# Transformer trunk with attention, convolution, dense FFN and eight routed experts

A Trainium2 kernel in Tile, and a series of changes to it. Each change is traced through the code, then its result is given.

The kernel keeps the residual `xt` in SBUF as two blocks of 128 tokens and alternates an attention and convolution phase with a mixer, which is dense in even layers and routed over eight experts in odd ones. `Stream` loads weights through nine `raw` buffers and splits all but the `CMP_L` ones into a high and a low part in four `wh`/`wl` buffers; `mm3` multiplies with three matmuls per product. For each expert, `moe_in` forms gate and up products in `bank_a` and `bank_b`, `moe_out` accumulates the down product over seven chunks in `acc` tiles, and `combine` adds the gated result back to `xt`. The closures in `beside`, `spread` and `side` place small pieces of work between the matmuls. Dependencies between tiles and the slot counts of each tag order the engines, and a final loop treats slots beyond 128 of an overfull expert.

## The inputs

The reference program's inputs, by name, type and shape:

~~~text
x: float32 [1, 256, 1024]
positions: int32 [1, 256]
attn_norm_g: float32 [2, 1024]
ffn_norm_g: float32 [2, 1024]
w_in: float32 [2, 1024, 2328]
w_out: float32 [2, 1024, 1024]
q_norm_g: float32 [2, 64]
k_norm_g: float32 [2, 3, 64]
cmp_pos_k: float32 [2, 32, 64]
cmp_w1_k: float32 [2, 2048, 128]
cmp_w2_k: float32 [2, 128, 64]
cmp_pos_v: float32 [2, 32, 64]
cmp_w1_v: float32 [2, 2048, 128]
cmp_w2_v: float32 [2, 128, 64]
conv_w: float32 [2, 31, 512]
conv_b: float32 [2, 512]
conv_ln_g: float32 [2, 512]
conv_ln_b: float32 [2, 512]
ffn_w_gate: float32 [1, 1024, 3584]
ffn_w_up: float32 [1, 1024, 3584]
ffn_w_down: float32 [1, 3584, 1024]
moe_router: float32 [1, 1024, 8]
moe_w_gate: float32 [1, 8, 1024, 3584]
moe_w_up: float32 [1, 8, 1024, 3584]
moe_w_down: float32 [1, 8, 3584, 1024]
~~~

## The kernel

This version passes the check below. Parts that the changes do not touch are left out, as marked.

~~~python
import math
from contextlib import ExitStack
import numpy as np
import concourse.bass as bass
import concourse.tile as tile
from concourse import mybir
from concourse.bass import ds
from concourse._compat import with_exitstack
F32 = mybir.dt.float32
F32R = mybir.dt.float32r
I32 = mybir.dt.int32
BF16 = mybir.dt.bfloat16
AF = mybir.ActivationFunctionType
ALU = mybir.AluOpType
AX = mybir.AxisListType
PSUM = bass.MemoryType.PSUM
P = 128
D = 1024
S = 256
NB = 2
DK = 8
HEADS = 8
KV = 2
G = 4
HD = 64
NCMP = 15
CMP_LEN = 32
CONV_K = 31
FF = 3584
NE = 8
EPS = 1e-6
BIG = 1e30
HUGE = 3e38
INV_FREQ = (np.float32(500000.0) ** (np.float32(-2.0) * np.arange(8, dtype=np.float32)
                                     / np.float32(16.0))).astype(np.float32)
TWO_PI_HI = 6.28125
TWO_PI_MID = 1.93500518798828125e-3
TWO_PI_LO = 3.0199159819e-7
MAGIC = 12582912.0
TINY = 1.1754943508222875e-38
RAW = 9
WB = 4
CMP_L = 16
NDT = (17, 16)
NPT = (0, 0)
SEQ = """
# ... lines 47 to 55 left out
BOUNDS = {("attn", 0): "ooooozyoomxohahmhmqhmhuhhth", ("ffn", 0): "oooozyooooaxmhhqhmhuhmhhht",
          ("attn", 1): "ooooozsrooxoamltqk"}
T2 = 8
def sub_ap(t, offset, ap):
    return bass.AP(tensor=t.tensor, offset=t.offset + offset, ap=ap)
@with_exitstack
def trunk(ctx: ExitStack, tc: tile.TileContext, x, positions, attn_norm_g, ffn_norm_g, w_in, w_out,
# ... lines 63 to 66 left out
    DEPTH = w_in.shape[0]
    const = ctx.enter_context(tc.tile_pool(name="const", bufs=1))
    par = ctx.enter_context(tc.tile_pool(name="par", bufs=1))
    rawp = ctx.enter_context(tc.tile_pool(name="rawp", bufs=RAW))
    wp = ctx.enter_context(tc.tile_pool(name="wp", bufs=WB))
    keep = ctx.enter_context(tc.tile_pool(name="keep", bufs=1))
    act2 = ctx.enter_context(tc.tile_pool(name="act2", bufs=2))
    nsm = ctx.enter_context(tc.tile_pool(name="nsm", bufs=2))
    pa = ctx.enter_context(tc.tile_pool(name="pa", bufs=2, space=PSUM))
    pb = ctx.enter_context(tc.tile_pool(name="pb", bufs=2, space=PSUM))
    pacc = ctx.enter_context(tc.tile_pool(name="pacc", bufs=2, space=PSUM))
    manual = ExitStack()
    manual.enter_context(tc.manual_schedule())
    def bank_a(name="ma"):
        return pa.tile([P, 512], F32, name=name, tag="ma")
    def bank_b(name="mb"):
        return pb.tile([P, 512], F32, name=name, tag="mb")
    def acc_bank(name="acc"):
        return pacc.tile([P, 2, 512], F32, name=name, tag="acc")
    def w_rows(w, k0, nk, c0, ncol):
        return w[k0 * P:(k0 + nk) * P, c0:c0 + ncol].rearrange("(k p) c -> p k c", p=P)
# ... lines 88 to 90 left out
        def conv_in(pair):
            return [(w_rows(w, 0, DK, 1304 + part * 512 + pair * 256, 256), DK, 256) for part in range(2)]
        def rows(c0):
            return [(w_rows(w, kk * 4, 4, c0, 512), 4, 512) for kk in range(2)]
# ... lines 95 to 101 left out
    def mix_items(wg, wu, wd, fc):
        its = []
        for w in (wg, wu):
            its += [(w_rows(w, kk * 4, 4, fc * 512, 512), 4, 512) for kk in range(2)]
        return its
    def down_items(wd, fc):
        return [(w_rows(wd, fc * 4 + kk * 2, 2, 0, D), 2, D) for kk in range(2)]
    def down_first(layer, left, fc):
        return layer % 2 == 1 and left == 0 and fc == 6
# ... lines 111 to 126 left out
    class Stream:
        def __init__(self):
            self.raws, self.parts, self.loaded, self.freed, self.split = {}, [], 0, 0, 0
            self.order = [[n for n, it in enumerate(items) if it[1] != CMP_L], [n for n, it in enumerate(items) if it[1] == CMP_L]]
        def load(self):
            while self.loaded < len(items) and self.loaded - self.freed < RAW:
                src, na, nn = items[self.loaded]
                r = rawp.tile([P, 2048], F32, name="raw").rearrange("p (a n) -> p a n", a=na)
# ... lines 135 to 141 left out
        def free(self, n):
            del self.raws[n]
            self.freed += 1
        def whole(self):
            n = self.order[1].pop(0)
            return n, self.raws[n]
        def convert(self, upto):
            while self.split < min(upto, 2 * len(self.order[0])):
# ... lines 150 to 156 left out
                h = wp.tile([P, per, nn], F32R, name="wh", tag="wh")
                lo = wp.tile([P, per, nn], F32R, name="wl", tag="wl")
# ... lines 159 to 164 left out
        def take(self, ahead=WB):
            if not self.parts:
                self.convert(self.split + 1)
            g, h, lo = self.parts.pop(0)
            self.convert(g + ahead)
            return h, lo
        def more(self, n=1):
            self.convert(self.split + n)
        def take_group(self, n):
            return [self.take(WB - j) for j in range(n)]
    stream = Stream()
    side = []
    def run_side(n=1):
        for _ in range(min(n, len(side))):
            side.pop(0)()
    xt = keep.tile([P, NB, D], F32, name="xt")
    nc.sync.dma_start(xt[:, 0], x[0, :P])
    def bcast_row(name, src_ap, off, n, eng, tag=None):
        t = par.tile([P, n], F32, name=name, tag=tag or name)
        eng.dma_start(t, sub_ap(src_ap, off, [[0, P], [1, n]]))
        return t
    pos_i = const.tile([P, NB], I32, name="pos_i")
    nc.scalar.dma_start(pos_i, positions.rearrange("o (b p) -> p (o b)", p=P))
    posc_i = const.tile([NCMP, 1], I32, name="posc_i")
# ... lines 189 to 193 left out
    jp = const.tile([P, P], F32, name="jp")
    nc.gpsimd.iota(jp, pattern=[[1, P]], base=0, channel_multiplier=-1,
                   allow_small_or_imprecise_dtypes=True)
    iot = const.tile([P, P], F32, name="iot")
    nc.gpsimd.iota(iot, pattern=[[1, P]], base=0, channel_multiplier=0,
                   allow_small_or_imprecise_dtypes=True)
    cend = const.tile([P, NB, 16], F32, name="cend")
    nc.gpsimd.iota(cend, pattern=[[-P, NB], [16, 16]], base=31, channel_multiplier=-1,
                   allow_small_or_imprecise_dtypes=True)
    hq = const.tile([P, HEADS], F32, name="hq")
    nc.gpsimd.iota(hq, pattern=[[-16, HEADS]], base=0, channel_multiplier=1,
                   allow_small_or_imprecise_dtypes=True)
    ltm = const.tile([P, NE, NE], F32, name="ltm")
    nc.gpsimd.iota(ltm, pattern=[[1, NE], [-1, NE]], base=0, channel_multiplier=0,
                   allow_small_or_imprecise_dtypes=True)
    nhalf = const.tile([P, 2 * HEADS], F32, name="nhalf")
    nc.vector.memset(nhalf, -0.5)
    ones = const.tile([P, P], F32, name="ones")
    nc.vector.memset(ones, 1.0)
    ident = const.tile([P, P], F32, name="ident")
    nc.vector.tensor_scalar(ident, jp, 0.0, None, op0=ALU.is_equal)
    upper = const.tile([P, P], F32, name="upper")
    nc.vector.tensor_scalar(upper, jp, 0.0, None, op0=ALU.is_gt)
    def rsqrt_mean(dst, ss, n):
        w = ss.shape[-1]
        p = ss.shape[0]
        nc.vector.tensor_scalar(dst, ss, 1.0 / n, EPS, op0=ALU.mult, op1=ALU.add)
        nc.gpsimd.tensor_tensor(dst, dst, nhalf[:p, :w], op=ALU.pow)
    def evac_split(hi, lo, src):
        nc.scalar.copy(hi, src)
        nc.vector.tensor_tensor(lo, src, hi.bitcast(F32), op=ALU.subtract)
    def mm3(dst, ah, al, bh, bl, start, stop, skip=False):
        nc.tensor.matmul(dst, ah, bh, start=start, stop=False, skip_group_check=skip)
        nc.tensor.matmul(dst, ah, bl, start=False, stop=False, skip_group_check=skip)
        nc.tensor.matmul(dst, al, bh, start=False, stop=stop, skip_group_check=skip)
    def act_pair(name):
        h = act2.tile([P, DK, S], F32R, name=name + "H", tag="actH")
        lo = act2.tile([P, DK, S], F32R, name=name + "L", tag="actL")
        return h, lo
    def transpose_split(src, hi, lo, bank):
        pt = bank("pt").rearrange("p (k t) -> p k t", k=4)
        for k in range(4):
            nc.tensor.transpose(pt[:, k], src[:, k * P:(k + 1) * P], ident)
        evac_split(hi, lo, pt)
    class Norm:
        def __init__(self, g, hi, lo, res=None):
            self.g, self.hi, self.lo, self.res = g, hi, lo, res
            self.ss = nsm.tile([P, NB, 2], F32, name="ss")
            self.rs = nsm.tile([P, NB], F32, name="rs")
            self.xn = {}
        def add(self, b):
            for n in range(2):
                ns = slice(n * 512, (n + 1) * 512)
                nc.vector.tensor_tensor(xt[:, b, ns], xt[:, b, ns], self.res[b][:, n], op=ALU.add)
        def square(self, b):
            for n in range(2):
                junk = nsm.tile([P, 512], BF16, name="junk", bufs=1)
# ... lines 251 to 254 left out
            rsqrt_mean(rs, rs, D)
        def scale(self, b):
            if self.res:
                self.add(b)
            self.square(b)
        def mul(self, b):
            t = self.xn[b] = nsm.tile([P, D], F32, name="xn")
            for n in range(2):
                ns = slice(n * 512, (n + 1) * 512)
                nc.vector.scalar_tensor_tensor(t[:, ns], xt[:, b, ns], self.rs[:, b:b + 1], self.g[:, ns],
                                               op0=ALU.mult, op1=ALU.mult)
        def tr(self, b, banks):
            t = self.xn.get(b, xt[:, b])
            for n in range(2):
                ks, bs = slice(n * 4, n * 4 + 4), slice(b * P, (b + 1) * P)
                transpose_split(t[:, n * 512:(n + 1) * 512], self.hi[:, ks, bs], self.lo[:, ks, bs],
                                banks[n])
        def turn(self, b, banks):
            self.mul(b)
            self.tr(b, banks)
    def boundary(key, nrm, tails, heads, banks, **more):
        ops = dict(o=lambda: tails.pop(0)(), h=lambda: heads.pop(0)(), m=stream.more,
                   z=lambda: nrm.scale(0), y=lambda: nrm.mul(0), x=lambda: nrm.tr(0, banks),
                   a=lambda: nrm.add(1), q=lambda: nrm.square(1), u=lambda: nrm.mul(1), t=lambda: nrm.tr(1, banks),
                   **more)
        for c in BOUNDS[key]:
            ops[c]()
# ... lines 282 to 297 left out
    def load_w2(layer):
        w2[layer] = par.tile([P, 2, HD], F32, name="w2" + str(layer), tag="w2")
        for i, t in enumerate((cmp_w2_k, cmp_w2_v)):
            nc.sync.dma_start(w2[layer][:, i], t[layer])
    invf = const.tile([P, 8], F32, name="invf")
    for j in range(8):
        nc.vector.memset(invf[:, j:j + 1], float(INV_FREQ[j]))
    def rope_angles(name, n, cols, posi):
        posf = const.tile([n, cols], F32, name=name + "f")
        nc.vector.tensor_copy(posf, posi)
        ang = const.tile([n, cols, 8], F32, name=name + "a")
        for c in range(cols):
            nc.vector.tensor_scalar(ang[:, c], invf[:n], posf[:, c:c + 1], None, op0=ALU.mult)
        k = const.tile([n, cols, 8], F32, name=name + "k")
# ... lines 312 to 317 left out
        ca = const.tile([n, cols, 8], F32, name=name + "c")
# ... lines 319 to 321 left out
    def rope_tables():
        def table(n, cols, name, ca, ang):
            cs = const.tile([n, cols, 2, 8], F32, name=name + "cs")
            sn = const.tile([n, cols, 2, 8], F32, name=name + "sn")
# ... lines 326 to 332 left out
    def setup_masks():
        cmask = const.tile([P, P], F32R, name="cmask")
        nc.vector.tensor_scalar(cmask, upper, BIG, None, op0=ALU.mult)
        later["identR"] = const.tile([P, P], F32R, name="identR")
        nc.vector.tensor_copy(later["identR"], ident)
        swapm = const.tile([P, P], F32, name="swapm")
        nc.vector.tensor_tensor(swapm, jp, jp, op=ALU.mult)
        nc.vector.tensor_scalar(swapm, swapm, 4096.0, None, op0=ALU.is_equal)
        cmpm = const.tile([P, NB, 16], F32, name="cmpm")
        nc.vector.tensor_scalar(cmpm, cend, 0.0, BIG, op0=ALU.is_gt, op1=ALU.mult)
        nc.vector.memset(cmpm[:, :, NCMP:], BIG)
        cvalid = const.tile([P, NB], F32, name="cvalid")
        nc.vector.tensor_scalar(cvalid, cend[:, :, 0], 0.0, None, op0=ALU.is_le)
        hm = const.tile([P, HEADS], F32, name="hm")
        hm2 = const.tile([P, HEADS], F32, name="hm2")
# ... lines 348 to 352 left out
    def setup_q(layer):
        nc.vector.tensor_scalar(qg[layer], qg[layer], -0.125, None, op0=ALU.mult)
    def setup_layer(layer):
        n = str(layer)
        cw[layer] = par.tile([P, 4, 34], F32, name="cw" + n, tag="cw")
        cw5[layer] = par.tile([P, 4, 34], F32, name="cw5" + n, tag="cw5")
# ... lines 359 to 363 left out
        wgH[layer] = par.tile([P, DK, 24], F32R, name="wgH" + n, tag="wgH")
        wgL[layer] = par.tile([P, DK, 24], F32R, name="wgL" + n, tag="wgL")
        evac_split(wgH[layer], wgL[layer], wgt[layer])
        posT[layer] = par.tile([P, 2, 16], F32, name="posT" + n, tag="posT")
# ... lines 368 to 374 left out
    def rope(sm, v, cs, sn):
        n, h = v.shape[0], v.shape[1]
        t1 = sm.tile([P, HEADS, 16], F32, name="rope1", bufs=1)[:n, :h]
        t2 = sm.tile([P, HEADS, 16], F32, name="rope2", bufs=1)[:n, :h]
# ... lines 379 to 385 left out
    for layer in range(DEPTH):
        phase = ExitStack()
        act = phase.enter_context(tc.tile_pool(name="attn", bufs=1))
        sm = phase.enter_context(tc.tile_pool(name="attn_sm", bufs=2))
        def t2k(shape, name, dtype=F32):
            return sm.tile(shape, dtype, name=name, tag="t2k", bufs=T2)
# ... lines 392 to 395 left out
        hT, hTL = nrm.hi, nrm.lo
        def token_mm(dst, w, b, k):
            mm3(dst, hT[:, k, b * P:(b + 1) * P], hTL[:, k, b * P:(b + 1) * P], w[0], w[1], k == 0, k == DK - 1)
        if layer == 0:
# ... lines 400 to 431 left out
        qT = act2.tile([P, HEADS, S], F32R, name="qT", tag="actH")
        qss = [sm.tile([P, HEADS], F32, name="qss") for _ in range(NB)]
        qn, qst = {}, {}
        def q_square(b):
            sq = t2k([P, HEADS, HD], "qsq")
            nc.scalar.activation(sq.rearrange("p h d -> p (h d)"), pq[b], AF.Square)
            nc.vector.tensor_reduce(qss[b], sq, AX.X, ALU.add)
            rsqrt_mean(qss[b], qss[b], HD)
        def q_rope(b):
            qn[b] = t2k([P, HEADS, HD], "qn")
            nc.vector.tensor_tensor(qn[b], pq[b].rearrange("p (h d) -> p h d", h=HEADS),
                                    qg[layer][:, None, :].to_broadcast([P, HEADS, HD]), op=ALU.mult)
            rope(sm, qn[b], cos_t[:, b], sin_t[:, b])
# ... lines 445 to 455 left out
        def q_turn(b, half):
            pt = bank_b("pqT").rearrange("p (g t) -> p g t", g=G)
            src = qst[b, half].bitcast(F32)
            for g in range(G):
                nc.tensor.transpose(pt[:, g], src[:, g].rearrange("p a d -> p (a d)"), ident)
            nc.scalar.copy(qT[:, half * G:half * G + G, b * P:(b + 1) * P], pt)
# ... lines 462 to 474 left out
        hpad = act.tile([P, 4, S + CONV_K - 1], F32, name="hpad")
        nc.gpsimd.memset(hpad[:, :, :CONV_K - 1], 0.0)
        cv = nsm.tile([P, D], F32, name="cv", tag="xn").rearrange("p (c t) -> p c t", c=4)
        cvg = nsm.tile([P, D], F32, name="cvg", tag="xn").rearrange("p (c t) -> p c t", c=4)
# ... lines 479 to 493 left out
        def tap_g(c, j, first):
# ... lines 495 to 497 left out
            else:
                tap = sm.tile([P, S], F32, name="tap", bufs=3)
# ... lines 500 to 502 left out
        def tap_p(pair, j, first, last):
# ... lines 504 to 506 left out
            dg = sm.tile([P, 2, P], F32, name="dg", tag="tap", bufs=3)
# ... lines 508 to 521 left out
        def some(lst, n):
            for _ in range(n):
                for pair in sorted(ready):
                    if lst[pair]:
                        lst[pair].pop(0)()
                        break
# ... lines 528 to 533 left out
        def kv_proj(k):
            w = stream.take()
            for b in range(NB):
                token_mm(pk[b], w, b, k)
        kss = [sm.tile([P, 4], F32, name="kss") for _ in range(NB)]
        kT = act2.tile([P, 2, 2, KV, S], F32R, name="kT", tag="actL")
        v_sb = act.tile([P, NB, 2, P], F32, name="v_sb")
        kns, kst = {}, {}
        def k_square(b):
            sq = t2k([P, 2, P], "ksq")
            nc.scalar.activation(sq, pkh[b][:, :, 0].rearrange("p s h d -> p s (h d)"), AF.Square)
            nc.vector.tensor_reduce(kss[b], sq.rearrange("p s (h d) -> p (s h) d", h=KV), AX.X, ALU.add)
            rsqrt_mean(kss[b], kss[b], HD)
        def k_rope(b):
            kn = kns[b] = t2k([P, 4, HD], "kn")
            nc.vector.tensor_tensor(kn.rearrange("p (s h) d -> p s h d", s=2), pkh[b][:, :, 0],
                                    kg[layer][:, 1:3, None, :].to_broadcast([P, 2, KV, HD]), op=ALU.mult)
            nc.scalar.copy(v_sb[:, b], pkh[b][:, :, 1].rearrange("p s h d -> p s (h d)"))
            rope(sm, kn, cos_t[:, b], sin_t[:, b])
# ... lines 553 to 559 left out
        def k_turn(b, part):
            pt = bank_a("pkT").rearrange("p (a t) -> p a t", a=4)
            src = kst[b][part].bitcast(F32)
            for a in range(4):
                nc.tensor.transpose(pt[:, a], src[:, a].rearrange("p c d -> p (c d)"), ident)
            nc.scalar.copy(kT[:, part, :, :, b * P:(b + 1) * P].rearrange("p s h t -> p (s h) t"), pt)
        rsum = [sm.tile([P, HEADS, 3], F32, name="rsum") for _ in range(NB)]
# ... lines 567 to 570 left out
        def scores(i):
# ... lines 572 to 575 left out
            nm = sm.tile([P, hs, 2], F32, name="nm", bufs=4)
# ... lines 577 to 598 left out
        def gate_proj(k):
            if k == 0:
                kvg["g"] = bank_b("pg")
            mm3(kvg["g"][:24, :S], wgH[layer][:, k], wgL[layer][:, k], hT[:, k], hTL[:, k], k == 0, k == DK - 1)
        blk = act.tile([P, 2, 16, 32], F32, name="blk", tag="a4")
        gate = act.tile([P, NB, 24], F32, name="gate")
        gates = [gate[:, b].rearrange("p (h r) -> p h r", r=3) for b in range(NB)]
        def cmp_proj_out():
            kvc = kvg["kvc"] = t2k([P, 2, S], "kvc")
            nc.scalar.copy(kvc, kvg["p"][:, 0])
        def cmp_swap():
            nc.tensor.matmul(kvg["p"][:, 1], later["swapm"], kvg["kvc"], start=True, stop=True)
# ... lines 611 to 619 left out
        def gate_tanh():
            gT = kvg["gT"] = sm.tile([24, S], F32, name="gT", tag="row", bufs=1)
            nc.scalar.activation(gT, kvg["g"][:24, :S], AF.Tanh, scale=0.5)
# ... lines 623 to 630 left out
        kcT = act.tile([P, KV, 2, 16], F32R, name="kcT")
        vblk = act.tile([P, HEADS, HD], F32, name="vblk")
# ... lines 633 to 644 left out
        def cmp_gelu():
            ph = cmp_t["ph"]
            hx = sm.tile([P, 2, 32], F32, name="hx", bufs=1)
            nc.vector.tensor_copy(hx[:, :, :31], ph[:, :, :31])
            xg = sm.tile([P, 2, 30], F32, name="cg", bufs=1)
            for i in range(2):
                nc.vector.tensor_scalar(xg[:, i], hx[:, i, :30], hx[:, i, 30:31], None, op0=ALU.add)
            x3 = sm.tile([P, 2, 30], F32, name="cg3", bufs=1)
# ... lines 653 to 657 left out
            hr = sm.tile([P, KV, G, 16], F32, name="hr", bufs=1)
# ... lines 659 to 662 left out
        def cmp_heads():
# ... lines 664 to 670 left out
            kc = sm.tile([16, KV, HD], F32, name="kc", bufs=1)
# ... lines 672 to 674 left out
            sq = sm.tile([NCMP, KV, HD], F32, name="kcsq", tag="kcd", bufs=1)
            nc.vector.tensor_tensor(sq, kc[:NCMP], kc[:NCMP], op=ALU.mult)
            ss = sm.tile([NCMP, KV], F32, name="kcss")
            nc.vector.tensor_reduce(ss, sq, AX.X, ALU.add)
            rsqrt_mean(ss, ss, HD)
            vr = sm.tile([P, HD], F32, name="vr", tag="hx", bufs=1)
# ... lines 681 to 684 left out
        def cmp_norm():
# ... lines 686 to 690 left out
            kcd = cmp_t["kcd"] = sm.tile([16, KV, 2, HD], F32, name="kcd", bufs=1)
            nc.vector.tensor_copy(kcd, cmp_t["kc"][:, :, None, :].to_broadcast([16, KV, 2, HD]))
        def cmp_keys():
            pt = bank_b("pkc")[:, :32].rearrange("p (k n) -> p k n", k=KV)
            for kv in range(KV):
                nc.tensor.transpose(pt[:, kv], cmp_t["kcd"][:, kv].rearrange("p c d -> p (c d)"),
                                    ident[:16, :16])
            evac_split(kcT[:, :, 0], kcT[:, :, 1], pt)
# ... lines 699 to 720 left out
        def cmp_scores(b):
# ... lines 722 to 724 left out
            sc = sm.tile([P, HEADS, 16], F32, name="scmp")
            nc.vector.tensor_tensor(sc, psc[:, :, 0], later["cmpm"][:, b][:, None, :].to_broadcast([P, HEADS, 16]), op=ALU.add)
            nc.vector.tensor_tensor(sc, psc[:, :, 1], sc, op=ALU.add)
            mn = sm.tile([P, HEADS], F32, name="mncmp")
            nc.vector.tensor_reduce(mn, sc, AX.X, ALU.min)
            nc.vector.tensor_tensor(sc, sc, mn[:, :, None].to_broadcast([P, HEADS, 16]), op=ALU.subtract)
            pcm = sm.tile([P, HEADS, 16], F32, name="pcmp")
            nc.scalar.activation(pcm, sc, AF.Exp, scale=-1.0)
            cst[b] = pcm
        def cmp_probs(b):
# ... lines 735 to 737 left out
            pcT = sm.tile([P, P], F32, name="pcT")
            nc.scalar.copy(pcT, ptc[:, :P])
            nc.vector.tensor_reduce(rsum[b][:, :, 0], pcm, AX.X, ALU.add)
            cfc = sm.tile([P, HEADS], F32, name="cfc")
# ... lines 742 to 753 left out
        def join(b):
            cf = sm.tile([P, HEADS, 2], F32, name="cf")
# ... lines 756 to 765 left out
        def turn(b):
            bs = slice(b * P, (b + 1) * P)
            transpose_split(ob[b].rearrange("p h d -> p (h d)"), mix[:, 0:4, bs], mixL[:, 0:4, bs], bank_b)
        ln = {}
        def ln_merge(pair):
            c = slice(2 * pair, 2 * pair + 2)
            if NPT[pair]:
                nc.vector.tensor_tensor(cv[:, c], cv[:, c], pcv[pair], op=ALU.add)
            if NDT[pair] + NPT[pair] < CONV_K:
                nc.vector.tensor_tensor(cv[:, c], cv[:, c], cvg[:, c], op=ALU.add)
        def ln_mean():
# ... lines 777 to 779 left out
            sqv = act.tile([P, 4, S], F32, name="sqv", tag="a4")
# ... lines 781 to 785 left out
        def ln_var():
# ... lines 787 to 791 left out
            rv = sm.tile([P, NB], F32, name="rv")
# ... lines 793 to 823 left out
        def out_attn(k, b):
            if b == 0 and k == 0:
                ws.extend(stream.take_group(4))
            out_mm(ws[k], k, b)
        def out_conv(k, b):
            if b == 0 and k == 0:
                ws.extend(stream.take_group(4))
            out_mm(ws[4 + k], 4 + k, b)
# ... lines 832 to 872 left out
        act = phase.enter_context(tc.tile_pool(name="mixer", bufs=1))
        mx2 = phase.enter_context(tc.tile_pool(name="mixer2", bufs=2))
        sm = phase.enter_context(tc.tile_pool(name="mixer_sm", bufs=2))
# ... lines 876 to 878 left out
        if layer % 2:
            hH = act.tile([P, NB, D], F32R, name="hH")
            hL = act.tile([P, NB, D], F32R, name="hL")
            lgT = act.tile([16, S], F32, name="lgT")
            rt2, pl = later["rt2"], bank_a("pl")
        def logits(b):
            bs = slice(b * P, (b + 1) * P)
            for k in range(DK):
                nc.tensor.matmul(pl[:16, bs], rt2[:, k], hT[:, k, bs], start=(k == 0), stop=False)
                nc.tensor.matmul(pl[:NE, bs], rt2[:, k, :NE], hTL[:, k, bs], start=False, stop=(k == DK - 1))
            nc.scalar.copy(lgT[:, bs], pl[:16, bs])
        def split_hi(b):
            nc.scalar.copy(hH[:, b], xt[:, b])
        def split_lo(b, eng):
            eng.tensor_tensor(hL[:, b], xt[:, b], hH[:, b].bitcast(F32), op=ALU.subtract)
        hid = {}
        if layer % 2 == 0:
            gb = bcast_row("gb", attn_norm_g, (layer + 1) * D, D, nc.sync, tag="g")
            pd = [acc_bank("pd") for _ in range(NB)]
            load_params(layer + 1, lambda shape, name: act.tile(shape, F32, name=name), nc.sync)
            gk = act.tile([DK, P], F32, name="gk")
            nc.sync.dma_start(gk, ffn_norm_g[layer + 1].rearrange("(k p) -> k p", p=P))
            rt = act.tile([P, DK, NE], F32, name="rt")
            nc.sync.dma_start(rt, moe_router[0].rearrange("(k p) e -> p k e", p=P))
            def params_in():
# ... lines 904 to 907 left out
                gT = later["gT"] = par.tile([P, DK], F32, name="gT")
                nc.vector.tensor_copy(gT, pg[:, :DK])
                nc.vector.tensor_tensor(rt, rt, gT[:, :, None].to_broadcast([P, DK, NE]), op=ALU.mult)
                rt2 = later["rt2"] = par.tile([P, DK, 2 * NE], F32R, name="rt2")
                evac_split(rt2[:, :, :NE], rt2[:, :, NE:], rt)
                two = later["two"] = par.tile([16, NE], F32, name="two")
                nc.vector.tensor_scalar(two, jp[:16, :NE], -float(NE), None, op0=ALU.is_equal)
                nc.vector.tensor_tensor(two, two, ident[:16, :NE], op=ALU.add)
            def ffn_in(fc, beside=None):
# ... lines 917 to 928 left out
                fh = mx2.tile([P, 4, S], F32R, name="fh")
                fl = mx2.tile([P, 4, S], F32R, name="fl")
                for j in range(2):
                    sg = sm.tile([P, 2, S], F32, name="sg")
# ... lines 933 to 936 left out
            def ffn_first():
                pg = [bank_a("pgt") for _ in range(NB)]
                ws = []
                def head(k):
                    ws.append(stream.take(0))
                    token_mm(pg[0], ws[k], 0, k)
# ... lines 943 to 945 left out
                fh = mx2.tile([P, 4, S], F32R, name="fh")
                fl = mx2.tile([P, 4, S], F32R, name="fl")
                sgs = []
                pu = [bank_b("put") for _ in range(NB)]
                for k in range(DK):
                    w = stream.take()
                    for b in range(NB):
                        token_mm(pu[b], w, b, k)
                        if k < 1:
                            sgs.append(sm.tile([P, 512], F32, name="sgt", tag="sg"))
                            nc.scalar.activation(sgs[b], pg[b], AF.Silu)
                for b in range(NB):
                    nc.vector.tensor_tensor(sgs[b], sgs[b], pu[b], op=ALU.mult)
                hid[0] = fh, fl
                return sgs
            def ffn_turn(sgs, b):
                bs = slice(b * P, (b + 1) * P)
                transpose_split(sgs[b], hid[0][0][:, :, bs], hid[0][1][:, :, bs], bank_b)
            def ffn_out(fc):
                fh, fl = hid.pop(fc)
                def mm(w, k, b):
                    bs = slice(b * P, (b + 1) * P)
                    for n in range(2):
                        ns = slice(n * 512, (n + 1) * 512)
                        mm3(pd[b][:, n], fh[:, k, bs], fl[:, k, bs], w[0][:, ns], w[1][:, ns],
                            fc == 0 and k == 0, fc == 6 and k == 3)
                if fc < 6:
                    for k in range(4):
                        w = stream.take()
                        for b in range(NB):
                            mm(w, k, b)
                else:
                    ws = []
                    def unit(b, k):
                        if not ws:
                            ws.extend(stream.take_group(4))
                        mm(ws[k], k, b)
                    return [lambda b=b, k=k: unit(b, k) for b in range(NB) for k in range(4)]
            sgs = ffn_first()
            for fc in range(7):
# ... lines 986 to 994 left out
            phase.close()
            prev = pd, tails
            continue
        lg = act.tile([P, NB, NE], F32, name="lg")
        rs, gT = nrm.rs, later["gT"]
        boundary(("attn", layer), nrm, tails, [], (bank_b, bank_b), s=lambda: split_hi(0),
                 r=lambda: split_lo(0, nc.vector), l=lambda: logits(0), k=lambda: logits(1))
        plg = bank_b("plg")[:, :NB * NE].rearrange("p (b n) -> p b n", b=NB)
        for b in range(NB):
            nc.tensor.matmul(plg[:, b], lgT[:, b * P:(b + 1) * P], later["two"], start=True, stop=True)
        nc.vector.tensor_tensor(lg, plg, rs[:, :, None].to_broadcast([P, NB, NE]), op=ALU.mult)
        split_hi(1)
        split_lo(1, nc.gpsimd)
        rank = act.tile([P, NB, NE], F32, name="rank")
        other = lg[:, :, None, :].to_broadcast([P, NB, NE, NE])
        own = lg[:, :, :, None].to_broadcast([P, NB, NE, NE])
        gt = sm.tile([P, NB, NE, NE], F32, name="gt", bufs=1)
        eq = sm.tile([P, NB, NE, NE], F32, name="eq", bufs=1)
# ... lines 1013 to 1017 left out
        sel = act.tile([P, NB, NE], F32, name="sel")
# ... lines 1019 to 1022 left out
        tv = act.tile([P, NB, 1 + NE], F32, name="tv")
        ge = tv[:, :, 1:]
        nc.vector.tensor_copy(tv[:, :, 0], rs)
        mx = sm.tile([P, NB], F32, name="mx")
        nc.vector.tensor_reduce(mx, lg, AX.X, ALU.max)
        nc.vector.tensor_tensor(ge, lg, mx[:, :, None].to_broadcast([P, NB, NE]), op=ALU.subtract)
        stream.more()
        nc.scalar.activation(ge, ge, AF.Exp)
        nc.scalar.activation(mx, mx, AF.Silu)
        slot = act.tile([P, NB, NE], F32, name="slot")
        nc.vector.scalar_tensor_tensor(slot.rearrange("p b e -> p (b e)"), ppos[:, :2 * NE], 1.0,
                                       sel.rearrange("p b e -> p (b e)"), op0=ALU.add, op1=ALU.mult)
        nc.vector.tensor_scalar(slot, slot, 1.0, None, op0=ALU.subtract)
        ohs = {}
        def one_hot(e):
            if e % 2 == 0:
                ohs[e // 2] = sm.tile([P, NB, 2, P], F32R, name="oh")
            for b in range(NB):
                nc.vector.tensor_scalar(ohs[e // 2][:, b, e % 2], iot, slot[:, b, e:e + 1], None, op0=ALU.is_equal)
        xgs, pds = {}, {}
        def gather(pair, banks):
            xg, xgL = act_pair("xg")
            for j in range(2):
                xgs[2 * pair + j] = xg[:, :, j * P:(j + 1) * P], xgL[:, :, j * P:(j + 1) * P]
            def unit(k):
                pgx = banks[k % 2]("pgx")[:, :2 * P]
                for m, src in enumerate((hH, hL)):
                    for b in range(NB):
                        nc.tensor.matmul(pgx, src[:, b, k * P:(k + 1) * P],
                                         ohs[pair][:, b].rearrange("p e s -> p (e s)"),
                                         start=(m == 0 and b == 0), stop=(m == 1 and b == 1))
                nc.scalar.activation(xg[:, k], pgx, AF.Copy, scale=gT[:, k:k + 1])
                nc.vector.scalar_tensor_tensor(xgL[:, k], pgx, gT[:, k:k + 1], xg[:, k].bitcast(F32),
                                               op0=ALU.mult, op1=ALU.subtract)
            return [lambda k=k: unit(k) for k in range(DK)]
        one_hot(0)
        one_hot(1)
        stream.more()
        first = gather(0, (bank_b, bank_b))
        first.pop(0)()
        first.pop(0)()
        sv = act.tile([P, NE, 1 + NE], F32, name="sv")
        srs = [sv[:, e, 0:1] for e in range(NE)]
        sgate = [sv[:, e, 1 + e:2 + e] for e in range(NE)]
        def gate_values():
            nc.vector.tensor_tensor(ge, ge, sel, op=ALU.mult)
            gs = sm.tile([P, NB], F32, name="gs")
            nc.vector.tensor_reduce(gs, ge, AX.X, ALU.add)
            nc.vector.reciprocal(gs, gs)
            nc.vector.tensor_tensor(ge, ge, gs[:, :, None].to_broadcast([P, NB, NE]), op=ALU.mult)
        def slot_scale():
            ps = bank_b("psr")[:, :1]
            for b in range(NB):
                nc.tensor.matmul(ps, ohs[0].bitcast(F32)[:, b, 0], rs[:, b:b + 1], start=(b == 0), stop=(b == NB - 1))
            nc.vector.tensor_copy(srs[0], ps)
        def slot_values(pair):
            ps = {}
            def unit(j):
                if j == 0:
                    ps["v"] = bank_b("psv")[:, :2 * (1 + NE)].rearrange("p (e n) -> p e n", e=2)
                for b in range(NB):
                    nc.tensor.matmul(ps["v"][:, j], ohs[pair].bitcast(F32)[:, b, j], tv[:, b],
                                     start=(b == 0), stop=(b == NB - 1))
                if j == 1:
                    nc.vector.tensor_copy(sv[:, 2 * pair:2 * pair + 2], ps["v"])
            return [lambda: unit(0), lambda: unit(1)]
        ov = act.tile([P, NE], F32, name="ov")
        orank = act.tile([P, NE], F32, name="orank")
        ostat = act.tile([P, 4], F32, name="ostat")
        ostat_i = act.tile([P, 4], I32, name="ostat_i")
        oslot = act.tile([P, NB, 3], F32, name="oslot")
        ogate = act.tile([P, NB, 3], F32, name="ogate")
        om = act.tile([P, 3, NE], F32, name="om")
        def overflow_a():
# ... lines 1097 to 1100 left out
            ovr = sm.tile([P, NE, NE], F32, name="ovr", bufs=1)
# ... lines 1102 to 1104 left out
        def overflow_b(j):
            nc.vector.scalar_tensor_tensor(om[:, j], orank, float(j), ov, op0=ALU.is_equal, op1=ALU.mult)
            t = sm.tile([P, NE], F32, name="omt")
            nc.vector.tensor_tensor(t, om[:, j], iot[:, :NE], op=ALU.mult)
            nc.vector.tensor_reduce(ostat[:, j:j + 1], t, AX.X, ALU.add)
            for src, dst in ((slot, oslot), (ge, ogate)):
                t = sm.tile([P, NB, NE], F32, name="omt2")
                nc.vector.tensor_tensor(t, src, om[:, j][:, None, :].to_broadcast([P, NB, NE]), op=ALU.mult)
                nc.vector.tensor_reduce(dst[:, :, j], t, AX.X, ALU.add)
        side += [gate_values]
        side += [overflow_a]
        side += [lambda j=j: overflow_b(j) for j in range(3)]
        side += [lambda: nc.vector.tensor_copy(ostat_i, ostat)]
        def moe_in(e, fc, beside):
            xg, xgL = xgs[e]
            pgu = []
            last = (e, fc) == (NE - 1, 6)
            sg = sm.tile([P, 512], F32, name="sgm")
            for bank in (bank_a, bank_b):
                pg = bank("pg")
                for k in range(DK):
                    if first:
                        first.pop(0)()
                    if pgu and k == 2:
                        nc.scalar.activation(sg, pgu[0], AF.Silu, scale=srs[e])
                    wh, wl = stream.take(2 if last and pgu else WB)
                    mm3(pg, xg[:, k], xgL[:, k], wh, wl, k == 0, k == DK - 1)
                    if k % 2 and bank is bank_a and beside:
                        beside.pop(0)()
                    if k % 4 == 1 and spread:
                        spread.pop(0)()
                if (e, fc) == (0, 0) and bank is bank_a:
                    slot_scale()
                pgu.append(pg)
            for j in range(2 if last else 1):
                fs = slice(j * 256, (j + 1) * 256) if last else slice(0, 512)
                nc.vector.scalar_tensor_tensor(sg[:, fs], pgu[1][:, fs], srs[e], sg[:, fs],
                                               op0=ALU.mult, op1=ALU.mult)
            return sg
        def moe_tr(e, fc, sg):
            fh = mx2.tile([P, 4, P], F32R, name="fh")
            fl = mx2.tile([P, 4, P], F32R, name="fl")
            if (e, fc) == (NE - 1, 6):
                for j in range(2):
                    pt = bank_a("pt").rearrange("p (k t) -> p k t", k=4)[:, :2]
                    for k in range(2):
                        nc.tensor.transpose(pt[:, k], sg[:, (2 * j + k) * P:(2 * j + k + 1) * P], ident)
                    evac_split(fh[:, 2 * j:2 * j + 2], fl[:, 2 * j:2 * j + 2], pt)
                    stream.more()
            else:
                transpose_split(sg, fh, fl, bank_a)
            hid[e, fc] = fh, fl
        def moe_out(e, fc, amid=None):
            fh, fl = hid.pop((e, fc))
            if fc == 0:
                pds[e] = [acc_bank("pd")[:, 0] for _ in range(2)] if e == NE - 1 else acc_bank("pd")
            pd = pds[e] if e == NE - 1 else [pds[e][:, n] for n in range(2)]
            def mm(w, k, n):
                ns = slice(n * 512, (n + 1) * 512)
                mm3(pd[n], fh[:, k], fl[:, k], w[0][:, ns], w[1][:, ns], fc == 0 and k == 0, fc == 6 and k == 3)
            if (e, fc) != (NE - 1, 6):
                for k in range(4):
                    w = stream.take()
                    if amid and k == 2:
                        amid()
                    for n in range(2):
                        mm(w, k, n)
                if fc == 6:
                    scaled(e, 0)
                    scaled(e, 1)
            else:
                ws = stream.take_group(4)
                for n in range(2):
                    for k in range(3):
                        mm(ws[k], k, n)
                for n in range(2):
                    mm(ws[3], 3, n)
                    scaled(e, n)
        ohTs, ys, pcs = {}, {}, {}
        def turn_one_hot(e):
            pt = bank_b("poh").rearrange("p (b t) -> p b t", b=4)
            for b in range(NB):
                nc.tensor.transpose(pt[:, b], ohs[e // 2].bitcast(F32)[:, b, e % 2], ident)
            ohTs[e] = sm.tile([P, NB, P], F32R, name="ohT")
            nc.scalar.copy(ohTs[e], pt[:, :NB])
        def scaled(e, n):
            if n == 0:
                ys[e] = [nsm.tile([P, D], F32R, name=name, tag="xn") for name in ("yh", "yl")]
            yh, yl = [y[:, n * 512:(n + 1) * 512] for y in ys[e]]
            pd = pds[e][n] if e == NE - 1 else pds[e][:, n]
            nc.scalar.activation(yh, pd, AF.Copy, scale=sgate[e])
            nc.vector.scalar_tensor_tensor(yl, pd, sgate[e], yh.bitcast(F32),
                                           op0=ALU.mult, op1=ALU.subtract)
        def combine(e, n, b):
            ns = slice(n * 512, (n + 1) * 512)
            yh, yl = [y[:, ns] for y in ys[e]]
            if e == NE - 1:
                pc = bank_b("pcomb")
            else:
                if (n, b) == (0, 0):
                    pcs[e] = acc_bank("pcomb")
                pc = pcs[e][:, b]
            nc.tensor.matmul(pc, ohTs[e][:, b], yh, start=True, stop=False)
            nc.tensor.matmul(pc, ohTs[e][:, b], yl, start=False, stop=True)
            nc.vector.tensor_tensor(xt[:, b, ns], xt[:, b, ns], pc, op=ALU.add)
            if e == NE - 1:
                nc.sync.dma_start(out[0, b * P:(b + 1) * P, ns], xt[:, b, ns])
        prev = None
        beside, spread = [], []
        parts = [(n, b) for n in range(2) for b in range(NB)]
        for e in range(NE):
            for fc in range(7):
                if fc == 1 and e:
                    for n, b in parts:
                        if e < NE - 1:
                            spread.append(lambda: None)
                        spread.append(lambda e=e, n=n, b=b: combine(e - 1, n, b))
                if fc == 1 and e % 2 == 1 and e + 1 < NE:
                    one_hot(e + 1)
                    one_hot(e + 2)
                if fc == 2 and e % 2 == 1 and e + 1 < NE:
                    beside += gather((e + 1) // 2, (bank_b, bank_b))
                if fc == 4 and (e == 0 or e % 2 == 1 and e + 1 < NE):
                    beside += slot_values((e + 1) // 2)
                if fc == 5:
                    beside += [lambda e=e: turn_one_hot(e)]
                if down_first(layer, NE - 1 - e, fc):
                    moe_out(*prev)
                    sg = moe_in(e, fc, beside)
                    moe_tr(e, fc, sg)
                else:
                    sg = moe_in(e, fc, beside)
                    if prev is not None:
                        moe_out(*prev, lambda: moe_tr(e, fc, sg))
                    else:
                        beside += [lambda: None, lambda e=e, fc=fc, sg=sg: moe_tr(e, fc, sg)]
                run_side(2)
                prev = e, fc
        moe_out(*prev)
        for n, b in parts:
            combine(NE - 1, n, b)
        manual.close()
        n_over = nc.values_load(ostat_i[0:1, 3:4], min_val=0, max_val=3)
        def raw_tile(src, shape):
            r = rawp.tile([P, 2048], F32, name="raw").rearrange("p (a n) -> p a n", a=shape[0])
            nc.sync.dma_start(r, src)
            return r
        with tc.For_i(0, n_over) as j:
            e = nc.values_load(ostat_i[0:1, ds(j, 1)], engines=[mybir.EngineType.SP], min_val=0, max_val=NE - 1)
            io = sm.tile([P, P], F32, name="io", tag="gt", bufs=1)
            nc.vector.tensor_scalar(io, iot, float(P), None, op0=ALU.add)
            og = sm.tile([P, NB, 2], F32, name="og")
            nc.vector.tensor_copy(og[:, :, 0], ogate[:, :, ds(j, 1)].rearrange("p b o -> p (b o)"))
            nc.vector.tensor_copy(og[:, :, 1], rs)
            o2h = sm.tile([P, NB, 2, P], F32R, name="o2h", tag="oh")[:, :, 0]
            for b in range(NB):
                nc.vector.tensor_scalar(o2h[:, b], io, oslot[:, b, ds(j, 1)], None, op0=ALU.is_equal)
            o2f = o2h.bitcast(F32)
            pog = bank_b("pog")
            pot = bank_a("pot").rearrange("p (b t) -> p b t", b=4)
            for b in range(NB):
                nc.tensor.matmul(pog[:, :2], o2f[:, b], og[:, b], start=(b == 0), stop=(b == NB - 1))
                nc.tensor.transpose(pot[:, b], o2f[:, b], ident)
            og2 = sm.tile([P, 2], F32, name="og2")
            nc.vector.tensor_copy(og2, pog[:, :2])
            oT = sm.tile([P, NB, P], F32, name="oT", tag="ohT")
            nc.vector.tensor_copy(oT, pot[:, :NB])
            xo = act2.tile([P, DK, P], F32, name="xo", tag="actH")
            for k in range(0, DK, 4):
                px = bank_b("px").rearrange("p (k s) -> p k s", k=4)
                for kk in range(4):
                    for m, src in enumerate((hH, hL)):
                        for b in range(NB):
                            nc.tensor.matmul(px[:, kk], src[:, b, (k + kk) * P:(k + kk + 1) * P], o2h[:, b],
                                             start=(m == 0 and b == 0), stop=(m == 1 and b == NB - 1))
                nc.vector.tensor_tensor(xo[:, k:k + 4], px, gT[:, k:k + 4, None].to_broadcast([P, 4, P]), op=ALU.mult)
            pd = acc_bank("pd")
            for fc in range(7):
                pgu = []
                for w in (moe_w_gate, moe_w_up):
                    pg = (bank_a if w is moe_w_gate else bank_b)("pg")
                    for kk in range(2):
                        wr = raw_tile(w[i][ds(e, 1), kk * 512:(kk + 1) * 512, fc * 512:(fc + 1) * 512]
                                         .rearrange("o (k p) c -> p (o k) c", p=P), (4, 512))
                        for k in range(4):
                            kf = kk * 4 + k
                            nc.tensor.matmul(pg, xo[:, kf], wr[:, k], start=(kf == 0), stop=(kf == DK - 1))
                    pgu.append(pg)
                sg = sm.tile([P, 512], F32, name="sgm", bufs=2)
                nc.scalar.activation(sg, pgu[0], AF.Silu, scale=og2[:, 1:2])
                nc.vector.scalar_tensor_tensor(sg, pgu[1], og2[:, 1:2], sg, op0=ALU.mult, op1=ALU.mult)
                pt = bank_a("pt").rearrange("p (k t) -> p k t", k=4)
                for k in range(4):
                    nc.tensor.transpose(pt[:, k], sg[:, k * P:(k + 1) * P], ident)
                fo = mx2.tile([P, 4, P], F32, name="fo", tag="fh")
                nc.vector.tensor_copy(fo, pt)
                for kk in range(2):
                    wr = raw_tile(moe_w_down[i][ds(e, 1), fc * 512 + kk * 256:fc * 512 + kk * 256 + 256]
                                     .rearrange("o (k p) c -> p (o k) c", p=P), (2, D))
                    for k in range(2):
                        for n in range(2):
                            nc.tensor.matmul(pd[:, n], fo[:, kk * 2 + k], wr[:, k, n * 512:(n + 1) * 512],
                                             start=(fc == 0 and kk == 0 and k == 0), stop=(fc == 6 and kk == 1 and k == 1))
            for n in range(2):
                yo = nsm.tile([P, D], F32, name="yo", tag="xn")[:, :512]
# ... lines 1310 to 1316 left out
_INS = ['x', 'positions', 'attn_norm_g', 'ffn_norm_g', 'w_in', 'w_out', 'q_norm_g', 'k_norm_g',
# ... lines 1318 to 1320 left out
_OUTS = [((1, 256, 1024), 'float32')]
def kernel(**inputs):
# ... lines 1323 to 1329 left out
    for name in _INS:
        a = _np.ascontiguousarray(inputs[name])
        arrays[f"in_{name}_dram"] = a
        args.append(nc.dram_tensor(f"in_{name}_dram", a.shape, _mybir.dt.from_np(a.dtype), kind="ExternalInput").ap())
    for i, (shape, dtype) in enumerate(_OUTS):
        dt = _mybir.dt.from_np(_np.dtype(dtype))
        args.append(nc.dram_tensor(f"out_{i}_dram", shape, dt, kind="ExternalOutput").ap())
# ... lines 1337 to 1341 left out
~~~

## The check

Each version is built for the chip and then run in the instruction-level simulator with its race detector on. The run must end, and the outputs must be finite and agree with the reference within bounds. A version can fail by a data race (a PSUM bank conflict among them), a semaphore race, a deadlock, NaN or inf, wrong values, a read of memory that it has not written, or a refusal by the build. The simulator fills memory that was never written with NaN and refuses most reads of bytes that still belong to an earlier tile. Tile gives a tile its slot at its first write; tiles of one tag take their slots in the order in which the code first writes them, while other ready work may be reordered; a deadlock over slots is found when the kernel is built.

## Change 1, to the kernel above

~~~diff
--- before.py
+++ after.py
@@ -1020,9 +1020,7 @@
         ppos = bank_b("ppos")
         nc.tensor.matmul(ppos[:, :2 * NE], upper, sel.rearrange("p b e -> p (b e)"), start=True, stop=False)
         nc.tensor.matmul(ppos[:, NE:2 * NE], ones, sel[:, 0], start=False, stop=True)
-        tv = act.tile([P, NB, 1 + NE], F32, name="tv")
-        ge = tv[:, :, 1:]
-        nc.vector.tensor_copy(tv[:, :, 0], rs)
+        ge = act.tile([P, NB, NE], F32, name="ge")
         mx = sm.tile([P, NB], F32, name="mx")
         nc.vector.tensor_reduce(mx, lg, AX.X, ALU.max)
         nc.vector.tensor_tensor(ge, lg, mx[:, :, None].to_broadcast([P, NB, NE]), op=ALU.subtract)
@@ -1061,31 +1059,18 @@
         first = gather(0, (bank_b, bank_b))
         first.pop(0)()
         first.pop(0)()
-        sv = act.tile([P, NE, 1 + NE], F32, name="sv")
-        srs = [sv[:, e, 0:1] for e in range(NE)]
-        sgate = [sv[:, e, 1 + e:2 + e] for e in range(NE)]
+        sgate = act.tile([P, NE], F32, name="sgate")
+        srs = act.tile([P, NE], F32, name="srs")
         def gate_values():
             nc.vector.tensor_tensor(ge, ge, sel, op=ALU.mult)
             gs = sm.tile([P, NB], F32, name="gs")
             nc.vector.tensor_reduce(gs, ge, AX.X, ALU.add)
             nc.vector.reciprocal(gs, gs)
             nc.vector.tensor_tensor(ge, ge, gs[:, :, None].to_broadcast([P, NB, NE]), op=ALU.mult)
-        def slot_scale():
-            ps = bank_b("psr")[:, :1]
+        def of_slots(dst, ps, e, src):
             for b in range(NB):
-                nc.tensor.matmul(ps, ohs[0].bitcast(F32)[:, b, 0], rs[:, b:b + 1], start=(b == 0), stop=(b == NB - 1))
-            nc.vector.tensor_copy(srs[0], ps)
-        def slot_values(pair):
-            ps = {}
-            def unit(j):
-                if j == 0:
-                    ps["v"] = bank_b("psv")[:, :2 * (1 + NE)].rearrange("p (e n) -> p e n", e=2)
-                for b in range(NB):
-                    nc.tensor.matmul(ps["v"][:, j], ohs[pair].bitcast(F32)[:, b, j], tv[:, b],
-                                     start=(b == 0), stop=(b == NB - 1))
-                if j == 1:
-                    nc.vector.tensor_copy(sv[:, 2 * pair:2 * pair + 2], ps["v"])
-            return [lambda: unit(0), lambda: unit(1)]
+                nc.tensor.matmul(ps, ohs[e // 2].bitcast(F32)[:, b, e % 2], src[:, b:b + 1], start=(b == 0), stop=(b == NB - 1))
+            nc.vector.tensor_copy(dst, ps)
         ov = act.tile([P, NE], F32, name="ov")
         orank = act.tile([P, NE], F32, name="orank")
         ostat = act.tile([P, 4], F32, name="ostat")
@@ -1126,19 +1111,17 @@
                     if first:
                         first.pop(0)()
                     if pgu and k == 2:
-                        nc.scalar.activation(sg, pgu[0], AF.Silu, scale=srs[e])
+                        nc.scalar.activation(sg, pgu[0], AF.Silu, scale=srs[:, e:e + 1])
                     wh, wl = stream.take(2 if last and pgu else WB)
                     mm3(pg, xg[:, k], xgL[:, k], wh, wl, k == 0, k == DK - 1)
                     if k % 2 and bank is bank_a and beside:
                         beside.pop(0)()
-                    if k % 4 == 1 and spread:
-                        spread.pop(0)()
                 if (e, fc) == (0, 0) and bank is bank_a:
-                    slot_scale()
+                    of_slots(srs[:, 0:1], bank_b("psr")[:, :1], 0, rs)
                 pgu.append(pg)
             for j in range(2 if last else 1):
                 fs = slice(j * 256, (j + 1) * 256) if last else slice(0, 512)
-                nc.vector.scalar_tensor_tensor(sg[:, fs], pgu[1][:, fs], srs[e], sg[:, fs],
+                nc.vector.scalar_tensor_tensor(sg[:, fs], pgu[1][:, fs], srs[:, e:e + 1], sg[:, fs],
                                                op0=ALU.mult, op1=ALU.mult)
             return sg
         def moe_tr(e, fc, sg):
@@ -1180,30 +1163,28 @@
                 for n in range(2):
                     mm(ws[3], 3, n)
                     scaled(e, n)
-        ohTs, ys, pcs = {}, {}, {}
+        ohTs, ys = {}, {}
         def turn_one_hot(e):
-            pt = bank_b("poh").rearrange("p (b t) -> p b t", b=4)
+            pt = bank_a("poh").rearrange("p (b t) -> p b t", b=4)
             for b in range(NB):
                 nc.tensor.transpose(pt[:, b], ohs[e // 2].bitcast(F32)[:, b, e % 2], ident)
             ohTs[e] = sm.tile([P, NB, P], F32R, name="ohT")
             nc.scalar.copy(ohTs[e], pt[:, :NB])
+            of_slots(sgate[:, e:e + 1], pt[:, 2, :1], e, ge[:, :, e])
+            if e + 1 < NE:
+                of_slots(srs[:, e + 1:e + 2], pt[:, 2, 1:2], e + 1, rs)
         def scaled(e, n):
             if n == 0:
                 ys[e] = [nsm.tile([P, D], F32R, name=name, tag="xn") for name in ("yh", "yl")]
             yh, yl = [y[:, n * 512:(n + 1) * 512] for y in ys[e]]
             pd = pds[e][n] if e == NE - 1 else pds[e][:, n]
-            nc.scalar.activation(yh, pd, AF.Copy, scale=sgate[e])
-            nc.vector.scalar_tensor_tensor(yl, pd, sgate[e], yh.bitcast(F32),
+            nc.scalar.activation(yh, pd, AF.Copy, scale=sgate[:, e:e + 1])
+            nc.vector.scalar_tensor_tensor(yl, pd, sgate[:, e:e + 1], yh.bitcast(F32),
                                            op0=ALU.mult, op1=ALU.subtract)
         def combine(e, n, b):
             ns = slice(n * 512, (n + 1) * 512)
             yh, yl = [y[:, ns] for y in ys[e]]
-            if e == NE - 1:
-                pc = bank_b("pcomb")
-            else:
-                if (n, b) == (0, 0):
-                    pcs[e] = acc_bank("pcomb")
-                pc = pcs[e][:, b]
+            pc = bank_b("pcomb")
             nc.tensor.matmul(pc, ohTs[e][:, b], yh, start=True, stop=False)
             nc.tensor.matmul(pc, ohTs[e][:, b], yl, start=False, stop=True)
             nc.vector.tensor_tensor(xt[:, b, ns], xt[:, b, ns], pc, op=ALU.add)
@@ -1224,10 +1205,6 @@
                     one_hot(e + 2)
                 if fc == 2 and e % 2 == 1 and e + 1 < NE:
                     beside += gather((e + 1) // 2, (bank_b, bank_b))
-                if fc == 4 and (e == 0 or e % 2 == 1 and e + 1 < NE):
-                    beside += slot_values((e + 1) // 2)
-                if fc == 5:
-                    beside += [lambda e=e: turn_one_hot(e)]
                 if down_first(layer, NE - 1 - e, fc):
                     moe_out(*prev)
                     sg = moe_in(e, fc, beside)
@@ -1239,6 +1216,8 @@
                     else:
                         beside += [lambda: None, lambda e=e, fc=fc, sg=sg: moe_tr(e, fc, sg)]
                 run_side(2)
+                if fc == 5:
+                    turn_one_hot(e)
                 prev = e, fc
         moe_out(*prev)
         for n, b in parts:
~~~

This change gives gates and norm scales their own tiles `ge`, `sgate` and `srs`, fills the last two per expert through `of_slots`, draws `pc` from `bank_b`, and drops the `spread` pop from `moe_in`. Two things are to be checked: whether each column of `srs` and `sgate` is written before its first reader, and whether every `combine` queued in `spread` is still called.

`turn_one_hot(e)` runs at `fc == 5` and fills `sgate[:, e:e + 1]` and, below the last expert, `srs[:, e + 1:e + 2]`. The first reader of that `srs` column is `moe_in(e + 1, 0)`. The first reader of the `sgate` column is `scaled(e, 0)` in `moe_out(e, 6)`, which is issued later still. Column 0 of `srs` is filled between the two banks of `moe_in(0, 0)`, ahead of the Silu at `pgu and k == 2`. Every column is written before it is read.

The diff deletes `spread.pop(0)()` from `moe_in`, and what remains of the expert loop only appends to `spread`. At `fc == 1` it appends eight entries for each of experts 1 to 6 and four for expert 7. Of these 52 entries, 28 are `combine` calls, for experts 0 to 6, and none is called.

After the loop, `combine(NE - 1, n, b)` adds expert 7 alone and sends the four pieces of `xt` to `out`. The rows in `ys[0]` to `ys[6]` never reach `xt`, so the output is finite and wrong.

Verdict: it gives wrong values.

Result: the version gave wrong values.

~~~text
output 0 (1, 256, 1024): relative error 2.644e-01 (under 2e-2 is asked for); farthest at (0, 209, 45): -0.996005654335022 for 1.3652368783950806
~~~

## Change 2, to the kernel above

~~~diff
--- before.py
+++ after.py
@@ -1215,19 +1215,12 @@
         for e in range(NE):
             for fc in range(7):
                 if fc == 1 and e:
-                    for n, b in parts:
-                        if e < NE - 1:
-                            spread.append(lambda: None)
-                        spread.append(lambda e=e, n=n, b=b: combine(e - 1, n, b))
+                    spread += [lambda e=e, n=n, b=b: combine(e - 1, n, b) for n, b in parts]
                 if fc == 1 and e % 2 == 1 and e + 1 < NE:
                     one_hot(e + 1)
                     one_hot(e + 2)
                 if fc == 2 and e % 2 == 1 and e + 1 < NE:
                     beside += gather((e + 1) // 2, (bank_b, bank_b))
-                if fc == 4 and (e == 0 or e % 2 == 1 and e + 1 < NE):
-                    beside += slot_values((e + 1) // 2)
-                if fc == 5:
-                    beside += [lambda e=e: turn_one_hot(e)]
                 if down_first(layer, NE - 1 - e, fc):
                     moe_out(*prev)
                     sg = moe_in(e, fc, beside)
@@ -1239,6 +1232,8 @@
                     else:
                         beside += [lambda: None, lambda e=e, fc=fc, sg=sg: moe_tr(e, fc, sg)]
                 run_side(2)
+                if fc == 5:
+                    turn_one_hot(e)
                 prev = e, fc
         moe_out(*prev)
         for n, b in parts:
~~~

This change queues the `combine` calls in `spread` without empty steps, removes the lines that add `slot_values` to `beside`, and calls `turn_one_hot` directly after `run_side`. Two things are to be checked: whether every `srs[e]` and `sgate[e]` slice of `sv` is written before it is read, and whether `ohTs[e]` is written before `combine` reads it.

`sv` has shape `[P, NE, 1 + NE]`; `srs[e]` is `sv[:, e, 0:1]` and `sgate[e]` is `sv[:, e, 1 + e:2 + e]`. Its printed writers are `slot_scale`, which fills `srs[0]` alone, and the closures of `slot_values(pair)`, which fill `sv[:, 2 * pair:2 * pair + 2]`. The diff deletes the line that queues those closures, so of the sixteen slices only `srs[0]` receives data.

Expert 0 runs its seven `moe_in` calls on `srs[0]`. In `moe_in(1, 0)`, at `k == 2` of the second bank, the Silu takes `scale=srs[1]`, a column of `sv` with no writer. Later in the same iteration, `moe_out(0, 6)` calls `scaled(0, 0)`, which reads the equally unwritten `sgate[0]`.

`ohTs[e]` is written by `turn_one_hot(e)` at `fc == 5`, and the first `combine` of that expert is popped in `moe_in(e + 1, 1)`, or called after the loop for expert 7, so this place holds. The unwritten columns of `sv` are bytes that still belong to an earlier tile, and the simulator refuses the read. A chip would scale by whatever lay there.

Verdict: it reads memory that it has not written, or goes out of bounds.

Result: the version read memory that it had not written, or went out of bounds.

~~~text
RuntimeError: Attempt to read data for sbuf tensor sv_5769 (id: 846) accessed memory that's potentially conflicting with
  - prT_5350 (line 391, id: 789)
~~~

## Change 3, to the kernel above

~~~diff
--- before.py
+++ after.py
@@ -1215,10 +1215,7 @@
         for e in range(NE):
             for fc in range(7):
                 if fc == 1 and e:
-                    for n, b in parts:
-                        if e < NE - 1:
-                            spread.append(lambda: None)
-                        spread.append(lambda e=e, n=n, b=b: combine(e - 1, n, b))
+                    spread += [lambda e=e, n=n, b=b: combine(e - 1, n, b) for n, b in parts]
                 if fc == 1 and e % 2 == 1 and e + 1 < NE:
                     one_hot(e + 1)
                     one_hot(e + 2)
~~~

This change queues the four `combine` calls of the previous expert in `spread` back to back for every expert, without the empty steps between them. Two things are to be checked: whether `ys[e - 1]` and `ohTs[e - 1]` are written before the earlier `combine` calls read them, and whether `pcs[e - 1]` and `pds[e]` each find a free slot of tag `acc` in the new order.

`moe_in` pops `spread` at `k % 4 == 1`, so at k = 1 and 5 in each of two banks: four pops per call. The four entries queued at `fc == 1` therefore all run inside `moe_in(e, 1)`. `ys[e - 1]` is written by `scaled` in `moe_out(e - 1, 6)`, which the loop issues in iteration (e, 0). `ohTs[e - 1]` is written when `turn_one_hot` is popped from `beside` in `moe_in(e - 1, 5)`; the eight gather entries from `fc == 2` and the two slot entries from `fc == 4` are gone by then at four pops per call. Both are written ahead of the first `combine`.

Tag `acc` has two slots. `pds[e - 1]` is last read by `scaled(e - 1, 1)` in iteration (e, 0), before `pcs[e - 1]` is first written. `pcs[e - 1]` is last read in `moe_in(e, 1)` at k = 5 of the second bank, before `moe_out(e, 0)` writes `pds[e]`. For expert 7, which takes two tiles, both slots have thus had their last reader earlier in the code, and no wait closes on itself.

Verdict: it passes the check.

Result: the version passed the check.

## Change 4, to the kernel above

~~~diff
--- before.py
+++ after.py
@@ -1198,12 +1198,7 @@
         def combine(e, n, b):
             ns = slice(n * 512, (n + 1) * 512)
             yh, yl = [y[:, ns] for y in ys[e]]
-            if e == NE - 1:
-                pc = bank_b("pcomb")
-            else:
-                if (n, b) == (0, 0):
-                    pcs[e] = acc_bank("pcomb")
-                pc = pcs[e][:, b]
+            pc = bank_b("pcomb")
             nc.tensor.matmul(pc, ohTs[e][:, b], yh, start=True, stop=False)
             nc.tensor.matmul(pc, ohTs[e][:, b], yl, start=False, stop=True)
             nc.vector.tensor_tensor(xt[:, b, ns], xt[:, b, ns], pc, op=ALU.add)
~~~

This change makes every `combine` take its own `bank_b` tile for `pc`, where the four calls of each expert before the last shared one `acc_bank` tile in `pcs`. Two things are to be checked: whether each `pc` finds a free slot of tag `mb` while `moe_in` accumulates `pg` in `bank_b`, and whether the `pds` tiles still get their slots of tag `acc` without `pcs` between them.

`bank_b` has two slots of tag `mb`. The most `combine` calls are popped in `moe_in(7, 1)`, which pops four: two during the `bank_a` half, then `pg` in `bank_b` is first written at k = 0, then two more at k = 1 and 5. `pg` keeps one slot until the closing `scalar_tensor_tensor`. Each `pc` is written by two matmuls and read by one add into `xt`, all inside its own `combine`, so the next `pc` waits for the other slot on nothing later in the code. Entries of `beside` run only in the `bank_a` half, where each `pgx` is likewise read inside its own unit, and `spread` is empty again by the end of `fc == 2`. Each `pc` also fills a whole 2 KiB bank, so its `start=True` clears no bits of `pg`.

In the expert loop, tag `acc` now serves only `pds`. Experts 0 to 6 hold one tile each, last read by `scaled(e, 1)` in iteration (e + 1, 0). Expert 7 takes two, first written in `moe_out(7, 0)` in iteration (7, 1), after the last read of `pds[6]`. Both slots can be returned by then, so these waits end.

Verdict: it passes the check.

Result: the version passed the check.

## Change 5, on top of change 3

~~~diff
--- before.py
+++ after.py
@@ -1215,7 +1215,7 @@
         for e in range(NE):
             for fc in range(7):
                 if fc == 1 and e:
-                    spread += [lambda e=e, n=n, b=b: combine(e - 1, n, b) for n, b in parts]
+                    spread += [f for n, b in parts for f in (lambda: None, lambda e=e, n=n, b=b: combine(e - 1, n, b))]
                 if fc == 1 and e % 2 == 1 and e + 1 < NE:
                     one_hot(e + 1)
                     one_hot(e + 2)
~~~

This change puts an empty step before each `combine` queued in `spread`, for every expert including the last. Two things are to be checked: whether each queued lambda keeps its own `e`, `n` and `b` and is popped before the final `combine` calls, and whether both `pds[NE - 1]` tiles can get slots of tag `acc` given when `pcs[NE - 2]` is last used.

Each queued call is `lambda e=e, n=n, b=b:`, so its indices are bound when it is made. Expert 7 now queues eight entries at `fc == 1`. `moe_in` pops four per call, so `moe_in(7, 1)` runs two empty steps, `combine(6, 0, 0)` and `combine(6, 0, 1)`; the other two calls run in `moe_in(7, 2)`, well ahead of the final loop. This place holds.

All four calls share `pcs[6]`, one of two slots of tag `acc`. Between the two halves stands `moe_out(7, 0)`, where `pds[7]` is two `acc` tiles. `mm(w, 0, 0)` gives the first the remaining slot, and it accumulates until `fc == 6`. `mm(w, 0, 1)` needs a third slot.

That slot must come from `pcs[6]`, whose last matmuls and adds are those of `combine(6, 1, 1)` in `moe_in(7, 2)`. Inside `tc.manual_schedule()` these matmuls stand behind the waiting one, and the Trainium skill's TensorE page says matmuls start in program order. The wait never ends. The stalled matmuls keep the four `wh` slots, the splits that wait for those keep the nine `raw` slots, and the build finds the deadlock.

Verdict: it deadlocks.

Result: the version deadlocked.

~~~text
DeadlockException: Deadlock detected!
Tile pd_13599 (needed by I-13607, InstMatmult from kernel.py::226) is waiting for a slot of tag 'acc' of pool 'pacc' (bufs=2); all of that tag's slots are held by pcomb_13532, pd_13598.
Tile wh_13612 (needed by I-13614, InstTensorCopy from kernel.py::159) is waiting for a slot of tag 'wh' (without tag= or offset=, a tile's tag is its name) of pool 'wp' (bufs=4); all of that tag's slots are held by wh_13562, wh_13572, wh_13587, wh_13600.
Tile raw_13641 (needed by I-13642, InstDMACopy from kernel.py::139) is waiting for a slot of tag 'raw' (without tag= or offset=, a tile's tag is its name) of pool 'rawp' (bufs=9); all of that tag's slots are held by raw_13404, raw_13426, raw_13449, raw_13480, raw_13510, raw_13536, raw_13560, raw_13585, raw_13610.
[cut]
~~~
